# A change to a kernel

A Trainium2 kernel in Tile. Each change is traced through the code before it is run; then its result is given, and at the end why.

## The inputs

From the reference program:

~~~python
D_MODEL = 1024
BATCH = 1
SEQ = 512
DEPTH = 1
GRID_W = 64
CTX_LEN = 256
HEAD_DIM = 64
ATTN_Q_HEADS = 8
ATTN_KV_HEADS = 2
ATTN_GROUP = ATTN_Q_HEADS // ATTN_KV_HEADS
WINDOW = 128
ATTN_BLOCK = 128
ROPE_BASE = 10000.0
DN_HEADS = 8
DN_HEAD_DIM = 64
CONV_W = 3
CHUNK = 64
N_DIR = 2
D_FF = 4 * D_MODEL
EPS = 1e-6
NEG_INF = -1e30
ATTN_WIDTH = ATTN_Q_HEADS * HEAD_DIM
KV_WIDTH = ATTN_KV_HEADS * HEAD_DIM
DN_WIDTH = DN_HEADS * DN_HEAD_DIM
IN_SPLITS = (ATTN_WIDTH, KV_WIDTH, KV_WIDTH, DN_WIDTH, DN_WIDTH, DN_WIDTH, DN_WIDTH,
             N_DIR * DN_HEADS, N_DIR * DN_HEADS, D_MODEL, D_MODEL)
IN_WIDTH = 4 * DN_WIDTH + ATTN_WIDTH + 2 * KV_WIDTH + 2 * N_DIR * DN_HEADS + 2 * D_MODEL
kernel_name = "hybrid_swa_gdn_dit_layer"
_drawn_inputs = setup_inputs
def setup_inputs(seed: int = 0) -> dict:
    key = jax.random.key(seed)
    ks = jax.random.split(key, 24)
    f32 = jnp.float32
    nrm = lambda k, shape, s: jax.random.normal(k, shape, f32) * s
    dt = jnp.exp(jax.random.uniform(ks[12], (DEPTH, N_DIR, DN_HEADS), f32, np.log(1e-3), np.log(1e-1)))
    return {
        "x": nrm(ks[0], (BATCH, SEQ, D_MODEL), 1.0),
        "c": nrm(ks[1], (BATCH, D_MODEL), 1.0),
        "ctx": nrm(ks[2], (BATCH, CTX_LEN, D_MODEL), 1.0),
        "c_ctx": nrm(ks[3], (D_MODEL,), 1.0),
        "w_ada": nrm(ks[4], (DEPTH, D_MODEL, 6 * D_MODEL), 0.5 * D_MODEL ** -0.5),
        "b_ada": nrm(ks[5], (DEPTH, 6 * D_MODEL), 0.02),
        "g_norm1": 1.0 + nrm(ks[6], (DEPTH, D_MODEL), 0.1),
        "w_in": nrm(ks[7], (DEPTH, D_MODEL, IN_WIDTH), D_MODEL ** -0.5),
        "q_norm_g": 1.0 + nrm(ks[8], (DEPTH, HEAD_DIM), 0.1),
        "k_norm_g": 1.0 + nrm(ks[9], (DEPTH, HEAD_DIM), 0.1),
        "attn_sink": nrm(ks[10], (DEPTH, ATTN_Q_HEADS), 0.5),
        "conv_w": nrm(ks[11], (DEPTH, CONV_W, 3 * DN_WIDTH), CONV_W ** -0.5),
        "a_log": jnp.log(jax.random.uniform(ks[13], (DEPTH, N_DIR, DN_HEADS), f32, 1.0, 16.0)),
        "dt_bias": dt + jnp.log(-jnp.expm1(-dt)),
        "dn_norm_g": 1.0 + nrm(ks[14], (DEPTH, DN_HEAD_DIM), 0.1),
        "w_br_attn": nrm(ks[15], (DEPTH, ATTN_WIDTH, D_MODEL), ATTN_WIDTH ** -0.5),
        "w_br_dn": nrm(ks[16], (DEPTH, DN_WIDTH, D_MODEL), DN_WIDTH ** -0.5),
        "w_out": nrm(ks[17], (DEPTH, D_MODEL, D_MODEL), D_MODEL ** -0.5),
        "g_norm2": 1.0 + nrm(ks[18], (DEPTH, D_MODEL), 0.1),
        "w_mlp1": nrm(ks[19], (DEPTH, D_MODEL, D_FF), D_MODEL ** -0.5),
        "w_mlp2": nrm(ks[20], (DEPTH, D_FF, D_MODEL), D_FF ** -0.5),
    }
def setup_inputs(seed=0):
    import zlib
    import numpy as np
    out = dict(_drawn_inputs(seed))
    spreads = {}
    factors = {'ctx': 3.959,
     'g_norm1': 2.722,
     'q_norm_g': 8.0,
     'k_norm_g': 8.0,
     'attn_sink': 8.0,
     'dn_norm_g': 5.387}
    for name, (base, spread) in spreads.items():
        noise = np.random.default_rng([zlib.crc32(name.encode()), seed]).standard_normal(out[name].shape)
        drawn = base * np.exp(spread * noise) if base else spread * noise
        out[name] = __import__('jax').numpy.asarray(drawn.astype(out[name].dtype))
    for name, factor in factors.items():
        out[name] = (out[name] * factor).astype(out[name].dtype)
    return out
~~~

## The kernel

This version passes the check below. Parts that the changes do not touch are left out, as marked.

~~~python
import heapq
import numpy as np
from contextlib import ExitStack
import concourse.bass as bass
import concourse.tile as tile
from concourse import mybir
from concourse._compat import with_exitstack
F32 = mybir.dt.float32
F32R = mybir.dt.float32r
BF16 = mybir.dt.bfloat16
AF = mybir.ActivationFunctionType
ALU = mybir.AluOpType
AX = mybir.AxisListType
PSUM = bass.MemoryType.PSUM
NU = 167
NWR, NWS = 2, 3
WAHEAD = 2
LODMA = 3, 19
FILL = 144, 28, 36, (8, 7, 3)
INV = 2, 12, 18, 0
QTS = 7, 5, 4, 7, 3, 6, 10, 7
CO = 1
LEAD = 0
ATT = 32
NHALF = 3
NONES, NWAIT = 30, 8
AHEAD = 2
LATE = 3
HPAUSE = 2
FPAUSE, CPAUSE = 12, 12
NPL = ()
WEARLY = 0
SIGNAL = 120
ND1 = 3
NGD = 5
P = 128
D = 1024
KT = D // P
SEQ = 512
CTX = 256
TOK = SEQ + CTX
HD = 64
NH = 8
CH = 64
HC = CH // 2
NCC = CTX // CH
NCL = SEQ // CH
NC_ = NCC + NCL
WINDOW = 128
EPS = 1e-6
NEG = -1e30
SET_L, SET_E, SET_S = "natural_log_exp_and_others", "exp_and_others", "silu_and_others"
TABLES = {AF.Ln: [SET_L], AF.Exp: [SET_L, SET_E], AF.Tanh: [SET_E, SET_S], AF.Silu: [SET_S]}
ZP, UP = (0, 0, 1, 1), (0, 1, 0, 1)
UORD, SORD = (0, 3, 1, 2), (0, 2, 1, 3)
UPOS, SPOS = [UORD.index(q) for q in range(4)], [SORD.index(q) for q in range(4)]
T_AK, T_AV, T_AQ, T_AB = 0, 1, 2, 6
T_DK, T_DV, T_DQ, T_DZ = 7, 11, 15, 19
T_GA, T_GD = 23, 31
N_IN = 39
class Buf:
    def __init__(self, arena, start, n, ap):
        self.arena, self.start, self.n, self.ap = arena, start, n, ap
    def __getitem__(self, k):
        return self.ap[k]
    def part(self, o, cols):
        u = self.arena.unit
        return Buf(self.arena, self.start + o // u, cols // u, self.ap[:, o:o + cols])
    def free(self):
        for i in range(self.start, self.start + self.n):
            assert self.arena.used[i]
            self.arena.used[i] = False
class Arena:
    def __init__(self, at, unit, n):
        self.at, self.unit, self.used, self.ptr = at, unit, [False] * n, 0
    def get(self, cols, keep=False):
        n, tot = -(-cols // self.unit), len(self.used)
        order = range(tot - n, -1, -1) if keep else [(self.ptr + i) % tot for i in range(tot)]
        for s in order:
            if s + n <= tot and not any(self.used[s:s + n]):
                break
        else:
            raise MemoryError(f"{cols} columns, {self.used.count(False)} units free")
        self.used[s:s + n] = [True] * n
        if not keep:
            self.ptr = (s + n) % tot
        return Buf(self, s, n, self.at(s * self.unit, cols))
@with_exitstack
def tile_layer(ctx: ExitStack, tc: tile.TileContext, I: dict, out: bass.AP, dbg=None):
    nc = tc.nc
    V, A, G, PE = nc.vector, nc.scalar, nc.gpsimd, nc.tensor
    low = -(-nc._sbuf_addr_for_side("left") // 32) * 32
    base = -(-low // 1024) * 1024
    nc.alloc_sbuf_tensor("arena", [P, NU * 256 + (base - low) // 4], F32, side="left")
    wp = ctx.enter_context(tc.tile_pool(name="wp", bufs=1))
    mats = ctx.enter_context(tc.tile_pool(name="mats", bufs=1))
    const = ctx.enter_context(tc.tile_pool(name="const", bufs=1))
    sb = ctx.enter_context(tc.tile_pool(name="sb", bufs=1))
    ps = ctx.enter_context(tc.tile_pool(name="ps", bufs=1, space=PSUM))
    uid = [0]
    def nm(s):
        uid[0] += 1
        return f"{s}_{uid[0]}"
    mem = Arena(lambda o, n: nc.alloc_sbuf_tensor_at(nm("m"), [P, n], F32, offset=base + o * 4).ap(), 256, NU)
    psum = ps.tile([P, 8 * 512], F32, name="banks")
    banks = Arena(lambda o, n: psum[:, o:o + n], 512, 8)
    def small(shape, name, dt=F32, bufs=4, tag=None):
        return sb.tile(shape, dt, tag=tag or name, bufs=bufs, name=nm(name))
    alloc, bank = mem.get, lambda n=1: banks.get(n * 512)
    def cload(key, shape, pool=const):
        t = pool.tile(list(shape), F32, name=f"c_{key}")
        nc.sync.dma_start(out=t, in_=I[key])
        return t
    def dump(key, ap):
        if dbg is not None and key in dbg:
            nc.sync.dma_start(out=dbg[key], in_=ap)
    r32 = lambda ap: ap.bitcast(F32R)
    f32_ = lambda ap: ap.bitcast(F32)
    bc = lambda ap, n: ap.unsqueeze(2).broadcast_to([ap.shape[0], ap.shape[1], n])
    nosync = mybir.DependencyInfo(mybir.DependencyClass.NoSync, mybir.DependencyReason.DATA)
    actg = {"set": None, "head": None, "ops": []}
    ties = []
    def tie(later, name):
        tc.add_manual_dep(later, name, nosync, reason="order")
        ties.append((later.name, name))
    def act(out_, in_, func, **kw):
        sets = TABLES.get(func)
        if sets and actg["set"] not in sets:
            head = A.preload_act_table_set(sets[0])
            for o in actg["ops"]:
                tie(head.ins, o.name)
            actg.update(set=sets[0], head=head.ins, ops=[head.ins])
        r = A.activation(out_, in_, func, **kw)
        if sets:
            tie(r.ins, actg["head"].name)
            actg["ops"].append(r.ins)
        return r
    cc = cload("cc", [P, KT, 2])
    prm = cload("prm", [P, 188])
    ones = mats.tile([P, P], F32, name="ones")
    V.memset(ones, 1.0)
    epsc = const.tile([P, 1], F32, name="epsc")
    V.memset(epsc, EPS)
    epsc4 = const.tile([P, 1], F32, name="epsc4")
    V.memset(epsc4, 4 * EPS)
    onec = const.tile([P, 1], F32, name="onec")
# ... lines 147 to 152 left out
    qgs = const.tile([P, 1], F32, name="qgs")
# ... lines 154 to 160 left out
    nsink = const.tile([P, 8], F32, name="nsink")
    V.tensor_scalar(nsink, sink, -1.0, None, op0=ALU.mult)
    def follow(later, earlier):
        tie(later.ins, earlier.ins.name)
    def split(src, hi, lo, eng=None):
        A.activation(r32(hi), src, AF.Copy)
        (eng or V).tensor_tensor(r32(lo), src, hi, op=ALU.subtract)
    wb_ = banks.get(512, True)
    for _ in range(NONES):
        PE.matmul(wb_[:, :P], ones, ones, start=True, stop=True)
# ... lines 171 to 175 left out
    bada1 = const.tile([P, KT], F32, name="bada1")
    V.tensor_scalar(bada1, bada[:, 8:16], 1.0, None, op0=ALU.add)
    def ada(kt):
        rp_ = banks.get(512, True)
        for half in range(2):
            wb = alloc(1024)
            nc.sync.dma_start(out=wb.ap, in_=I["wada1"][kt, half])
            for g in range(4):
                last[0] = PE.matmul(rp_[32 * g:32 * g + 32, :256], scond[:, half * 4 + g], wb[:, g * 256:(g + 1) * 256],
                                    start=(half == 0), stop=(half == 1))
            wb.free()
        return rp_
    last = [None]
    xs_, cs_ = alloc(8 * SEQ), alloc(8 * CTX)
    for k2 in range(KT // 2):
        nc.sync.dma_start(out=xs_[:, k2 * 1024:(k2 + 1) * 1024], in_=I["xT"][k2])
    modA = const.tile([P, KT, 2], F32, name="modA")
    modS = const.tile([P, KT, 2], F32, name="modS")
    def columns(kt, rp_):
        rb_ = alloc(256)
        A.activation(rb_.ap, rp_[:, :256], AF.Copy)
        rp_.free()
        mp_ = banks.get(512, True)
        mp = mp_[:, 0:4].rearrange("p (h n) -> p h n", h=2)
        for half in range(2):
            last[0] = PE.matmul(mp[:, half, :], rb_[:, half * P:(half + 1) * P], prm[:, 184:186], start=True, stop=True)
        if kt == 0:
            wb_ = banks.get(512, True)
            for _ in range(NWAIT):
                PE.matmul(wb_[:, :P], ones, rb_[:, :P], start=True, stop=True)
# ... lines 206 to 211 left out
    def wload(src, n=KT, bufs=None, late=False):
        raw = wp.tile([P, KT, P], F32, tag="wr", bufs=NWR, name=nm("wr"))[:, :n]
# ... lines 214 to 216 left out
        else:
            hi, lo = (wp.tile([P, KT, P], F32, tag=t, bufs=NWS, name=nm(t))[:, :n] for t in ("wh", "wl"))
# ... lines 219 to 227 left out
    def load_early():
        bb = alloc(1024), alloc(1024)
        ebufs.extend(bb)
        early.append((wload(I["win"][list(EARLY)[len(early)]], bufs=bb), bank(2)))
    def mm3(acc, w, xs, start=True, stop=True, ks=None):
        ks = list(range(len(xs))) if ks is None else ks
        n = len(ks)
        for i, k in enumerate(ks):
            xhi, xlo = xs[i]
            PE.matmul(acc, w[0][:, k, :], xhi, start=(start and i == 0), stop=False)
            PE.matmul(acc, w[0][:, k, :], xlo, start=False, stop=False)
            r = PE.matmul(acc, w[1][:, k, :], xhi, start=False, stop=(stop and i == n - 1))
        return r
    def modulate(t, src, r, sc, sh, hi, lo, eng=V):
        V.scalar_tensor_tensor(t, src, sc, r, op0=ALU.mult, op1=ALU.mult)
        upper[0] = A.activation(r32(hi), t, AF.Identity, bias=sh)
        eng.scalar_tensor_tensor(r32(lo), t, sh, hi, op0=ALU.add, op1=ALU.subtract)
        return r32(hi), r32(lo)
    rp0 = ada(0)
# ... lines 247 to 254 left out
    def norm1(src, nt, n, r, sq_after=None):
# ... lines 256 to 270 left out
        ss = bank()
        follow(PE.matmul(ss[:, :n], ones, tot[:, :n], start=True, stop=True), last[0])
        tot.free()
        act(r, ss[:, :n], AF.Ln, bias=epsc, scale=1.0 / D)
# ... lines 275 to 278 left out
    def features(kt):
        t = alloc(768)
        o, oc = kt * 1024, kt * 512
        if len(hx) == kt:
            hx.append(modulate(t[:, :512], xt[kt], rx, modA[:, kt, 0:1], modS[:, kt, 0:1],
                               H[:, o:o + 512], H[:, o + 512:o + 1024]))
        if len(normed) == 2:
            hc.append(modulate(t[:, 512:768], ct_[kt], rc, modA[:, kt, 1:2], modS[:, kt, 1:2],
                               HCb[:, oc:oc + 256], HCb[:, oc + 256:oc + 512]))
        t.free()
    def early_x(w, acc, k):
        return mm3(acc[:, :512], w, [hx[k]], start=(k == 0), stop=(k == KT - 1), ks=[k])
    normed = [norm1(xs_, 4, SEQ, rx)]
    follow(w0, normed[0])
# ... lines 293 to 297 left out
    low0 = early_x(*early[0], 0)
    follow(low0, last[0])
    last[0] = low0
    normed.append(norm1(cs_, 2, CTX, rc, hi0))
    for kt in range(KT):
        features(kt)
        if kt + AHEAD < KT:
            columns(kt + AHEAD, ada(kt + AHEAD))
        if len(early) < len(EARLY):
            load_early()
        for (w, acc), k0 in zip(early, EARLY.values()):
            for k in range(kt + 1) if kt == k0 else (kt,):
                if k or acc is not early[0][1]:
                    early_x(w, acc, k)
                mm3(acc[:, 512:768], w, [hc[k]], start=(k == 0), stop=(k == KT - 1), ks=[k])
    for b in ebufs + [xs_, cs_, rstd, scb]:
        b.free()
    ident = cload("ident", [P, P], mats)
    bones = cload("bones", [P, P], mats)
    identb = mats.tile([P, P], BF16, name="identb")
    V.tensor_copy(identb, ident)
    maskb = mats.tile([P, 2, P], BF16, name="maskb")
# ... lines 320 to 323 left out
    cs = alloc(1024, True)
    cost, sint = cs[:, :512], cs[:, 512:]
    nc.sync.dma_start(out=cost, in_=I["cost"])
    nc.sync.dma_start(out=sint, in_=I["sint"])
    selq = cload("selq", [64, 80])
# ... lines 329 to 342 left out
    wq += [(I["wbr"][1, ct], 4) for ct in range(8)] + [(I["wout"][ct], KT) for ct in range(8)]
    wq = [lambda a=a, i=i: wload(*a, late=LODMA[0] <= i < LODMA[1]) for i, a in enumerate(wq)]
    wn = [wq.pop(0)() for _ in range(WAHEAD)]
    def wnext():
        w = wn.pop(0)
        if wq:
            wn.append(wq.pop(0)())
        return w
    def in_tile_steps(ti, with_ctx):
        for (_, e), t in zip(early, EARLY):
            if t == ti:
                return e
        w = wnext()
        acc = bank(2 if with_ctx else 1)
        for k in range(KT):
            mm3(acc[:, :512], w, hx[k:k + 1], start=(k == 0), stop=(k == KT - 1), ks=[k])
            if with_ctx:
                mm3(acc[:, 512:768], w, hc[k:k + 1], start=(k == 0), stop=(k == KT - 1), ks=[k])
            if k < KT - 1:
                yield
        return acc
    def in_tile(ti, with_ctx):
        g = in_tile_steps(ti, with_ctx)
        while True:
            try:
                next(g)
            except StopIteration as e:
                return e.value
    def qk_norm(acc, n, gain, turn=False):
        t = alloc(1024)
        raw, sq = t[:, :n], t[:, 512:512 + n]
# ... lines 374 to 377 left out
        if turn:
            rot = alloc(512)
            V.stream_shuffle(rot.ap, raw, [(i + 16) % 32 for i in range(32)])
            V.tensor_tensor(raw, raw, cost, op=ALU.mult)
            V.tensor_tensor(rot.ap, rot.ap, sint, op=ALU.mult)
            V.tensor_tensor(raw, raw, rot.ap, op=ALU.add)
# ... lines 384 to 390 left out
    Q = [b.ap.rearrange("p (b j t) -> p b j t", b=4, j=4) for b in Qb]
    KH, KLo = [alloc(768, True), alloc(768, True)], [alloc(768, True), alloc(768, True)]
    VS = alloc(1536, True)
    own = [slice(0, 64), slice(64, 128)]
    for kv in range(2):
        G.memset(KLo[kv][own[1 - kv]], 0.0)
    def k_attn():
        acc = yield from in_tile_steps(T_AK, True)
# ... lines 399 to 401 left out
        for src, o in ((t[:, :512], slice(0, 512)), (t2[:, :CTX], slice(512, 768))):
            for kv, r in enumerate(own):
                for r2 in own:
                    A.activation(r32(KH[kv][r2, o]), src[r], AF.Copy)
                V.tensor_tensor(r32(KLo[kv][r, o]), src[r], KH[kv][r, o], op=ALU.subtract)
# ... lines 407 to 409 left out
    def v_attn():
# ... lines 411 to 418 left out
        p3, v3_ = pt[:, :768].rearrange("p (b c) -> p b c", b=6), VS.ap.rearrange("p (b c) -> p b c", b=6)
        for kv, r in enumerate(own):
            o = 128 * kv
            hi, lo = v3_[:, :, o + 64 * kv:o + 64 * kv + 64], v3_[:, :, o + 64 * (1 - kv):o + 64 * (1 - kv) + 64]
# ... lines 423 to 425 left out
    def q_attn(j):
        acc = yield from in_tile_steps(T_AQ + j, False)
        t = qk_norm(acc.ap, SEQ, qgs, True)
        acc.free()
        src = t[:, :512].rearrange("p (b t) -> p b t", b=4)
        for kv, r in enumerate(own):
            split(src[r], Q[kv][r, :, j, :], Q[kv][own[1 - kv], :, j, :])
        t.free()
        yield
    pkd = {}
    def span(qb):
        b0, b1 = max(qb - 1, 0), min(qb + 1, 3)
        nb = b1 - b0 + 1
        return b0, b1, nb, nb * P + CTX
    def scores(qb, kv):
        b0, b1, nb, n = span(qb)
        nl = nb * P
        l0 = 512 - nl
        ks = slice(b0 * P, (b1 + 1) * P)
        pkd[qb, kv] = probs, pks = [], []
        st = small([P, 4, 4], "st", bufs=4)
        nsk = nsink[:, kv * 4:kv * 4 + 4]
        mask = lambda loc: ((loc[:, :P], 0, qb > 0), (loc[:, nl - P:], 1, qb < 3))
        def masked(loc):
            ms = [m for m in mask(loc) if m[2]]
            for m in ms:
                PE.matmul(m[0], identb, maskb[:, m[1], :], start=False, stop=(m is ms[-1]))
        nj = 2 if nb == 2 else 1
        for j in range(0, 4, nj):
            if nb == 2:
                s = bank(2)
                both = lambda t: r32(t.rearrange("p (s k) -> p s k", k=2 * P)[:, b0 // 2:3:2 - b0 // 2])
                for x in range(2):
                    qa, sv = r32(Q[kv][:, qb, j + x, :]), s[:, x * 512:x * 512 + 512]
                    PE.matmul(sv, qa, both(KH[kv].ap), start=True, stop=False)
                    PE.matmul(sv, qa, both(KLo[kv].ap), start=False, stop=False)
                    masked(sv[:, :nl])
                svs = s.ap.rearrange("p (h k) -> p h k", h=2)
            else:
                s = bank(2)
                qa = r32(Q[kv][:, qb, j, :])
                loc, cx = s[:, l0:512], s[:, 512:768]
                PE.matmul(loc, qa, r32(KH[kv][:, ks]), start=True, stop=False)
                PE.matmul(cx, qa, r32(KH[kv][:, 512:]), start=True, stop=False)
                PE.matmul(loc, qa, r32(KLo[kv][:, ks]), start=False, stop=False)
                PE.matmul(cx, qa, r32(KLo[kv][:, 512:]), start=False, stop=True)
                masked(loc)
                svs = s[:, l0:768].rearrange("p (h k) -> p h k", h=1)
            js = slice(j, j + nj)
            V.tensor_reduce(st[:, 0, js], svs, axis=AX.X, op=ALU.max)
            V.scalar_tensor_tensor(st[:, 1, js], st[:, 0, js], -1.0, nsk[:, js], op0=ALU.mult, op1=ALU.min)
            if j % 2 == 0:
                pks.append(alloc(2 * n))
# ... lines 479 to 492 left out
    def outputs(qb, kv):
# ... lines 494 to 496 left out
        cols = [b0 + b for b in range(nb)] + [4, 5]
        last = None
        def values():
            i0, vs, ph = last
            for x, vo in enumerate(vs):
                i = i0 + x
                v = r32(VS[:, vo * 256 + kv * P:vo * 256 + (kv + 1) * P])
                PE.matmul(pv.ap, v, r32(ph[0][:, x * 512:x * 512 + 512]), start=(i == 0), stop=False)
                PE.matmul(pv.ap, v, r32(ph[1][:, x * 512:x * 512 + 512]), start=False, stop=(i == len(cols) - 1))
            for b in ph:
                b.free()
# ... lines 508 to 540 left out
    def weave(*work):
        done = [0] * len(work)
        while True:
            left = [(d / n, i) for i, (d, (_, n)) in enumerate(zip(done, work)) if d < n]
            if not left:
                break
            i = min(left)[1]
            next(work[i][0], None)
            done[i] += 1
    def conv(y, acc, ci):
        n = y.shape[-1]
        w = [cw[:, 3 * ci + j:3 * ci + j + 1] for j in range(3)]
        A.activation(y, acc, AF.Copy, scale=w[1])
        V.scalar_tensor_tensor(y[:, 1:], acc[:, :n - 1], w[0], y[:, 1:], op0=ALU.mult, op1=ALU.add)
        V.scalar_tensor_tensor(y[:, :n - 1], acc[:, 1:], w[2], y[:, :n - 1], op0=ALU.mult, op1=ALU.add)
    def silu2(y, x):
        t = alloc(x.shape[-1])
        act(t.ap, x, AF.Tanh, scale=0.5)
        V.scalar_tensor_tensor(y, t.ap, 1.0, x, op0=ALU.add, op1=ALU.mult)
        t.free()
# ... lines 561 to 575 left out
    nega = const.tile([16, 16], F32, name="nega")[:, :1]
# ... lines 577 to 596 left out
    def kv_tile(ti, ci, dst):
        acc = in_tile(ti, True)
        conv(dst[:, :SEQ], acc[:, :512], ci)
        conv(dst[:, SEQ:TOK], acc[:, 512:768], ci)
        acc.free()
# ... lines 602 to 606 left out
    def col(c):
        return SEQ + c * CH if c < NCC else (c - NCC) * CH
    NM = NC_ * 4
# ... lines 610 to 616 left out
    gtok, btok = (const.tile([P, 2, NM], F32, name=n) for n in ("gtok", "btok"))
# ... lines 618 to 621 left out
    gsp = const.tile([P, 2, 2, NM], F32, name="gsp")
    split(gtok, gsp[:, 0], gsp[:, 1])
    eg = const.tile([P, 5, NM], F32, name="eg")
    eG, tb, tbO = eg[:, 0:2], eg[:, 2:4], eg[:, 4]
    egl = const.tile([P, 2, NM], F32, name="egl")
# ... lines 627 to 638 left out
    bO = const.tile([P, NM], F32, name="bO")
# ... lines 640 to 643 left out
    ED = [alloc(1024, True) for _ in range(2)]
    EO = alloc(1024, True)
    NTO = [alloc(512, True) for _ in range(3)]
# ... lines 647 to 667 left out
        for _ in half_products(kk, gi, kT):
# ... lines 669 to 707 left out
    def fw(src, t):
        V.transpose(mat(t), src.rearrange("p (m i) -> p i m", i=HC))
    def bw(src, t):
        V.transpose(t.rearrange("p (j i) -> p i j", i=HC), src.rearrange("p (m i) -> p i m", i=HC))
    X, X3 = [], []
    def new_x(n):
        b = alloc(1024 * n, True)
        v = b.ap.rearrange("p (n r s) -> p n r s", n=n, s=HC)
        X.append((b, v))
        X3.extend(v[:, i] for i in range(n))
# ... lines 718 to 734 left out
    def back(dst, g, swap):
        V.transpose(dst.rearrange("p m i -> p i m"), X3[g].rearrange("p r s -> p s r") if swap else X3[g])
    def combine(nto, XTf, XRf, XTb, XRb, XAf, XAb, inplace, between=lambda: None):
# ... lines 738 to 748 left out
        XO = bank()
# ... lines 750 to 769 left out
    def strided(ap, *dims):
        return bass.AP(ap.tensor, ap.offset, [list(ap.ap[0]), *map(list, dims)])
# ... lines 772 to 784 left out
    KTM, VTM = [None] * 3, [None] * 3
    qT = []
    def q_tile(q):
        acc = yield from in_tile_steps(T_DQ + q, False)
        qT.append(alloc(SEQ, True))
        conv(qT[q].ap, acc.ap, 0 + q)
        acc.free()
        yield
    def mats():
        for q in range(4):
            l2n(kT[q].ap, 1.0, ((0, SEQ), (SEQ, TOK)), epsc)
            yield
        for gi in range(3):
            yield from chunk_mats(gi)
    def attn_in():
        yield from k_attn()
        for j in range(4):
            yield from q_attn(j)
        yield from v_attn()
# ... lines 804 to 817 left out
    def v_tile(q):
        vT.append(alloc(TOK, True))
        kv_tile(T_DV + q, 8 + q, vT[q])
    pre = []
    def invert_all():
        yield from invert(X[0], lowm.ap)
        pre.append(True)
        lowm.free()
        new_x(2)
        fw(neg[1].ap, X[1][0][:, :1024])
        bw(neg[2].ap, X[1][0][:, 1024:])
        neg[1].free()
        neg[2].free()
        yield
        yield from invert(X[1])
    inv = invert_all()
    def run_inv(n):
        for _ in range(n):
            next(inv, None)
    def seq(*fs):
        for f in fs:
            f()
            yield
# ... lines 841 to 845 left out
    XA = [None, None]
    v64 = lambda ap: ap.rearrange("p (m i) -> p m i", i=CH)
    def silu_v():
        for q in range(4):
            silu2(vT[q].ap, vT[q].ap)
    def to_tokens(dst, src, g):
        dst[g] = alloc(1024, True)
        tok_major(src, dst[g], range(4 * g, 4 * g + 4), ZP if dst is VTM else UP)
# ... lines 854 to 869 left out
        for kind, i in todo:
# ... lines 871 to 889 left out
    def q_tiles():
        for q in range(4):
            yield from q_tile(q)
        for n, _ in enumerate(gate_tiles(gates[:ND1])):
            if n % 3 == 2:
                yield
# ... lines 896 to 905 left out
    for _ in qts:
# ... lines 907 to 925 left out
    modT = const.tile([P, 4, 8], F32, name="modT")
    def late_mod(grp):
        for j in range(8):
            wa = alloc(1024)
            nc.sync.dma_start(out=wa.ap, in_=I["wada2"][grp, j])
            V.scalar_tensor_tensor(wa.ap, wa.ap, 0.5, scr.ap, op0=ALU.mult, op1=ALU.mult, accum_out=modT[:, grp, j:j + 1])
            wa.free()
            if j == 7:
                V.tensor_tensor(modT[:, grp], modT[:, grp], bada[:, 16 + 8 * grp:24 + 8 * grp], op=ALU.add)
            yield
    late = (x for grp in range(4) for x in late_mod(grp))
    late_n = [0]
    def filler():
        yield from br_a()
        yield from gate_tiles(gates[ND1:12 + NGD])
    fill = filler()
    def run_late(n):
        for _ in range(n):
            if late_n[0] < 24:
                late_n[0] += 1
                next(late)
    def run_fill(n):
        for _ in range(n):
            next(fill, None)
# ... lines 950 to 954 left out
    def chain_step(d, step):
        lat = step >= NCC
        c = step if d == 0 else NC_ - 1 - (step - NCC) if lat else NCC - 1 - step
        cl = c - NCC if lat else c
        S, last = state[d], step == NC_ - 1
        m4 = slice(c * 4, c * 4 + 4)
        z = zb[d]
# ... lines 962 to 967 left out
        if S is not None:
            for x, src in enumerate((kT, qT) if lat else (kT,)):
                for q in (0, 2, 1, 3):
                    for a in range(2):
# ... lines 972 to 975 left out
            R = Rb.ap
            V.tensor_tensor(hv2(by2(R)), hv2(zt[:, :, 0:128]), bc2(eG[:, d, m4]), op=ALU.mult)
            V.scalar_tensor_tensor(R, vt, -0.5, R, op0=ALU.mult, op1=ALU.add)
        else:
            R = vt
        yield
        u = zt[:, :, 256:384]
        def place(q):
            o = 512 * (UPOS[q] // 2) + 256 + 64 * (UPOS[q] % 2)
            return slice(o, o + HD)
        for q in (0, 1, 3, 2):
            for a in range(2):
                r = r2[a ^ ZP[q]]
                PE.matmul(z[r2[a ^ UP[q]], place(q)], XA[lat][d][r, (cl * 4 + q) * CH:(cl * 4 + q + 1) * CH],
                          R[r, q * HD:(q + 1) * HD], start=True, stop=True)
        if S is not None:
            Rb.free()
        if not last:
            uk = alloc(256)
            V.tensor_tensor(hv2(by2(uk.ap)), hv2(u), bc2(tb[:, d, m4]), op=ALU.mult)
# ... lines 996 to 1002 left out
        yield
        if not last:
            sn = zt[:, :, 384:512]
            for q in range(4):
# ... lines 1007 to 1022 left out
        if lat:
# ... lines 1024 to 1037 left out
            zqb.free()
    def steps(r):
        for step in r:
            both = [chain_step(d, step) for d in range(2)]
            for _ in range(3):
                for g in both:
                    next(g, None)
                yield
    def rest():
        for q in range(4):
            l2n(qT[q].ap, HD ** -0.5, ((0, SEQ),), epsc4)
            yield
        for g in (1, 2):
            to_tokens(VTM, vT, g)
            yield
        for t in vT:
            t.free()
        for g in (1, 2):
            to_tokens(KTM, kT, g)
            yield
    to_tokens(VTM, vT, 0)
    to_tokens(KTM, kT, 0)
    weave((steps(range(NCC)), 3 * NCC), (inv, 40), (fill, FILL[0]), (rest(), 9))
    for _ in inv:
        pass
# ... lines 1063 to 1085 left out
    IA = [alloc(2048, True), alloc(2048, True)]
# ... lines 1087 to 1094 left out
        for _ in half_products(qq, 1 + g, qT):
# ... lines 1096 to 1121 left out
    ot = ot_.ap.rearrange("p (c q v) -> p c q v", c=NCL, q=4)
    for n, _ in enumerate(steps(range(NCC, NC_))):
        run_fill(FILL[3][n % 3])
        if n % 3 == 1 and n < 3 * NCL // 2:
            run_late(1)
    for _ in fill:
# ... lines 1128 to 1159 left out
    for _ in gate_tiles(gates[12 + NGD:]):
        pass
    H.free()
    Y = [alloc(1024) for _ in range(8)]
# ... lines 1164 to 1184 left out
    def residual(ct, acc, cols):
        x = xn_[ct][:, cols]
        V.scalar_tensor_tensor(x, acc.ap[:, cols], gt1h[:, ct:ct + 1], x, op0=ALU.mult, op1=ALU.add)
        sq = ssq if ct == 0 else alloc(512)
        A.activation(sq[:, cols], x, AF.Square)
        if ct:
            V.tensor_tensor(ssq[:, cols], ssq[:, cols], sq[:, cols], op=ALU.add)
            sq.free()
# ... lines 1193 to 1203 left out
    MH = [[alloc(2048, True) for _ in range(2)] for _ in range(2)]
# ... lines 1205 to 1209 left out
    wfirst = []
    ts = []
    def norm(n):
        cols = halves[n]
        ssx = bank()
        PE.matmul(ssx[:, cols], ones, ssq[:, cols], start=True, stop=True)
        act(rx[:, cols], ssx[:, cols], AF.Ln, bias=epsc, scale=1.0 / D)
        ssx.free()
        act(rx[:, cols], rx[:, cols], AF.Exp, scale=-0.5)
        ts.append(alloc(2048))
        for kt in range(KT):
            modulate(ts[-1][:, kt * 256:kt * 256 + 256], xn_[kt][:, cols], rx[:, cols], mA[:, kt:kt + 1],
                     modT[:, 1, kt:kt + 1], f32_(mh[n][kt][0]), f32_(mh[n][kt][1]))
    first = []
    def load_first():
        for i in range(NHALF):
            bufs = [alloc(1024), alloc(1024)]
            first.append([bufs, wload(I["wm1"][i], bufs=bufs)])
    if WEARLY:
        load_first()
    for n, cols in enumerate(halves):
        for i in range(NHALF):
            if n and i == NHALF - 1:
                norm(0)
            mm3(accs[i][:, cols], wlast[i], cut(ys, cols))
            residual(8 - NHALF + i, accs[i], cols)
    for b in accs:
        b.free()
    if not WEARLY:
        load_first()
    for f in first:
        f.append(bank())
    for n, cols in enumerate(halves):
        for i, (_, w, acc) in enumerate(first):
            mm3(acc[:, cols], w, mh[n])
            if n == i == 0:
# ... lines 1246 to 1250 left out
    class Pair:
        def __init__(self, f):
            self.f, self.w = f, {}
        def parts(self, src, *names):
            n = src.shape[-1]
            hi, lo = alloc(n), alloc(n)
            split(src, hi.ap, lo.ap)
            for i, w in enumerate(names):
                self.w[w] = [b.part(i * 512, 512) for b in (hi, lo)]
        def load1(self):
            raw = [alloc(1024), alloc(1024)]
            for i, r in enumerate(raw):
                nc.sync.dma_start(out=r.ap, in_=I["wm1"][self.f + i].rearrange("p k c -> p (k c)"))
            b11, b21, b12, b22 = [r.part(o, 512) for r in raw for o in (0, 512)]
# ... lines 1265 to 1271 left out
            for b in (t13, b11, b12):
                b.free()
            self.left = b21, b22, t2_
        def load2(self):
            b21, b22, t = self.left
            self.parts(b21.ap, "21")
            self.parts(b22.ap, "22")
            V.tensor_tensor(t.ap, b21.ap, t.ap, op=ALU.subtract)
            self.parts(t.ap, "T4")
            for b in self.left:
                b.free()
        def prod(self, dst, x, w):
            n = 0
            for k in range(4):
                for i, j in ((0, 0), (0, 1), (1, 0)):
                    PE.matmul(dst, r32(self.w[w][i][:, k * P:(k + 1) * P]), xs7[x][k][j], start=(n == 0), stop=(n == 11))
                    n += 1
            for b in self.w.pop(w):
                b.free()
        def first(self):
            x, y = bank(), bank()
            self.o, self.u = alloc(1024), alloc(512)
# ... lines 1294 to 1325 left out
    def combos():
        t1, t2 = ts
        sS = [alloc(1024) for _ in range(4)]
        V.tensor_tensor(sS[2].ap, t1[:, :1024], t2[:, :1024], op=ALU.subtract)
        V.tensor_tensor(sS[1].ap, t2[:, 1024:], sS[2].ap, op=ALU.subtract)
        V.tensor_tensor(sS[0].ap, t2[:, :1024], t2[:, 1024:], op=ALU.add)
        V.tensor_tensor(sS[3].ap, t1[:, 1024:], sS[1].ap, op=ALU.subtract)
        for b in ts:
            b.free()
        sh1 = small([P, 4], "sh1", bufs=1)
        sh2 = modT[:, 1]
        V.tensor_tensor(sh1, sh2[:, 0:4], sh2[:, 4:8], op=ALU.add)
        AS = [alloc(2048, True) for _ in range(4)]
# ... lines 1339 to 1355 left out
    FT = 8
    pairs = [[Pair(hf * FT + f) for f in range(0, FT, 2)] if hf else [] for hf in range(4)]
    for hf in range(4):
        act_, xs = [], []
        for f in range(0 if hf else FT):
            if first:
                bufs, _, acc = first.pop(0)
            else:
                bufs = [alloc(1024), alloc(1024)]
# ... lines 1365 to 1385 left out
        ps_ = pairs[hf]
        for i, p_ in enumerate(ps_):
            p_.first()
            if i:
                p_.load2()
            if i + 1 < len(ps_):
                p_.second()
            if i + 2 < len(ps_):
                ps_[i + 2].load1()
        ws = [w2(0), w2(1)]
        if hf:
            ps_[-1].second()
        accs = [bank(), bank()]
        ks = list(range(FT))
        for cols in (ks[:FT - 2], ks[FT - 2:]):
            for acc, w in zip(accs, ws):
                mm3(acc.ap, w, [xs[k] for k in cols], start=(cols[0] == 0), stop=(cols[-1] == FT - 1), ks=cols)
        for ct in range(8):
            if ct > 1:
                accs.append(bank())
                mm3(accs[ct].ap, w2(ct), xs)
            V.scalar_tensor_tensor(xn_[ct], accs[ct].ap, modT[:, 3, ct:ct + 1], xn_[ct], op0=ALU.mult, op1=ALU.add)
            accs[ct].free()
            if hf == 3:
                nc.sync.dma_start(out=out[ct], in_=xn_[ct])
            if hf < 3 and ct in (3, 5):
                (pairs[hf + 1][0].load1 if ct == 3 else pairs[hf + 1][0].load2)()
        for b in act_:
            b.free()
        if hf < 3:
            pairs[hf + 1][1].load1()
    return ties
class Step:
    RINGS = {"wr": NWR, "wh": NWS, "wl": NWS, "st": 4}
    def __init__(self, ins):
        self.name, self.ins, self.kind = ins.name, ins, type(ins).__name__
        self.eng = str(ins.engine).split(".")[-1]
        outs, ins_ = ([o for o in os if getattr(o, "bass_ap", None) is not None] for os in (ins.outs, ins.ins))
        self.writes, self.reads = (sorted({c for o in os for c in self.cells(o.bass_ap)}) for os in (outs, ins_))
        both = [o.bass_ap for o in outs + ins_]
        shared = [c for c in self.reads if c[0] == "bank"]
        self.writes, self.reads = self.writes + shared, [c for c in self.reads if c not in shared]
        self.tiles = {a.tensor.name: a.tensor.manual_sbuf_range for a in both}
        size = lambda a: int(np.prod([n for _, n in a.ap[1:]]))
        self.cols = max([size(a) for a in both], default=1)
        self.bytes = max([4 * a.ap[0][1] * size(a) for a in both], default=0)
        self.psum = any(o.bass_ap.tensor.name.startswith("banks") for o in ins_)
        if self.kind == "InstMatmult":
            self.tile, self.cols, self.dtype = tuple(ins.tile_size), size(outs[0].bass_ap), str(ins_[0].dtype)
    @staticmethod
    def cells(a):
        t = a.tensor
        if "DRam" in type(t).__name__:
            return []
        row = int(np.prod(list(t.shape)[1:]))
        p0, c0 = divmod(a.offset, row)
        quads = range(p0 // 32, (p0 + a.ap[0][1] - 1) // 32 + 1)
        cols = np.array([c0])
        for s, n in a.ap[1:]:
            cols = np.unique(cols[:, None] + np.arange(n) * s)
        if t.name.startswith("banks"):
            return [("bank", int(b), 0) for b in np.unique(cols // 512)]
        cols = np.unique(cols // HC) if t.manual_sbuf_range else cols
        return [(t.name, int(c), q) for c in cols for q in quads]
    def cost(self):
        n = self.cols
        if self.kind == "InstMatmult":
            if self.dtype.endswith("32r"):
                return max(60, 7 + .43 * n if n < 512 else 226), 300
            if self.dtype.endswith("16"):
                return 60, 200
            if self.tile == (P, P):
                return max(60, 110 if n <= P else 1.68 * n), 400
            return (142 if self.tile[0] == P else 42 if self.tile[1] > HC else 20), 250
        if self.kind == "InstStreamTranspose":
            return 2010, 2100
        if self.eng == "DVE":
            own = 67 + 1.04 * n + 60 * self.psum if n > 8 else 100
            return own, own + 85
        if self.eng == "Activation":
            own = 1290 if "Load" in self.kind else max(195, 36 + .893 * n) + 20 * self.psum
            return own, own + 130
        return 550, 560
def needs(steps, ties):
    at = {s.name: k for k, s in enumerate(steps)}
    before = [set() for _ in steps]
    for later, name in ties:
        before[at[later]].add(at[name])
    users, rings = {}, {tag: [] for tag in Step.RINGS}
    for k, s in enumerate(steps):
        for t in s.tiles:
            tag = t.split("_")[0]
            if tag in rings:
                if t not in users:
                    rings[tag].append(t)
                users.setdefault(t, []).append(k)
    for tag, ts in rings.items():
        for old, new in zip(ts, ts[Step.RINGS[tag]:]):
            before[users[new][0]].update(users[old])
    places = {}
    for k, s in enumerate(steps):
        for t, place in s.tiles.items():
            if place:
                places.setdefault(t, (place, []))[1].append(k)
    for n, (place, ks) in enumerate(list(places.values())):
        gate = len(before)
        before.append(set())
        for (lo, hi), old in list(places.values())[:n]:
            if lo < place[1] and place[0] < hi:
                before[gate].update(k for k in old if k < ks[0])
                for o in (o for o in old if o > ks[0]):
                    before[o].update(k for k in ks if k < o)
                    for k in (k for k in ks if k > o):
                        before[k].add(o)
        for k in ks:
            before[k].add(gate)
    wrote, read = {}, {}
    for k, s in enumerate(steps):
        for c in s.reads:
            if c in wrote:
                before[k].add(wrote[c])
        for c in s.writes:
            before[k].update(read.pop(c, ()))
            if c in wrote:
                before[k].add(wrote[c])
            wrote[c] = k
        for c in s.reads:
            read.setdefault(c, []).append(k)
        before[k].discard(k)
    return before
def arrange(tc, nc, ties):
    steps = [Step(i) for i in nc.cur_bb.bb.instructions if "Boundary" not in type(i).__name__]
    before = needs(steps, ties)
    after, left, ready = [[] for _ in before], [len(b) for b in before], [0.] * len(before)
    for k, b in enumerate(before):
        for p in b:
            after[p].append(k)
    engines = {"PE", "DVE", "Activation", "Pool", "SP"}
    free, links = dict.fromkeys(engines, 0.), {"SP": 0., "Pool": 0.}
    coming, here, last = {e: [] for e in engines}, {e: [] for e in engines}, {}
    def release(ns, at_):
        for n in ns:
            ready[n] = max(ready[n], at_(n))
            left[n] -= 1
            if not left[n]:
                if n < len(steps):
                    heapq.heappush(coming[steps[n].eng], (ready[n], n))
                else:
                    release(after[n], lambda _: ready[n])
    first = [n for n, b in enumerate(before) if not b]
    for n in first:
        left[n] = 1
    release(first, lambda _: 0.)
    order = mybir.DependencyInfo(mybir.DependencyClass.NoSync, mybir.DependencyReason.DATA)
    for _ in steps:
        t, e = min((free[e] if here[e] else max(free[e], coming[e][0][0]), e) for e in engines if here[e] or coming[e])
        while coming[e] and coming[e][0][0] <= t:
            heapq.heappush(here[e], heapq.heappop(coming[e])[1])
        k = heapq.heappop(here[e])
        s = steps[k]
        if "DMA" in s.kind:
            rate, lag = (400., 1000) if e == "SP" else (159., 900)
            links[e] = max(t + lag, links[e]) + s.bytes / rate
            own, end = (350 if e == "SP" else 900), links[e] + 1300
        else:
            own, end = s.cost()
            end += t
        free[e] = t + own
        own_ = "DMA" not in s.kind
        def seen(n):
            same = own_ and n < len(steps) and steps[n].eng == e
            return free[e] if same and e == "PE" else end + 20 if same else end + SIGNAL
        release(after[k], seen)
        if e in last:
            tc.add_manual_dep(s.ins, last[e], order, reason="order")
        last[e] = s.name
def _constants():
    c = {}
    i = np.arange(P)
    c["ident"] = np.eye(P, dtype=np.float32)
    c["bones"] = (i[:, None] // 64 == i[None] // 64).astype(np.float32)
    m = np.zeros((P, 2, P), np.float32)
    m[:, 0] = np.where(i[None] >= i[:, None], 0.0, NEG)
    m[:, 1] = np.where(i[None] <= i[:, None], 0.0, NEG)
    c["masks"] = m.reshape(P, 256)
    nf = HD // 4
    fr = (np.float32(10000.0) ** (-np.arange(nf, dtype=np.float32) / np.float32(nf))).astype(np.float32)
    t = np.arange(SEQ)
    pos = np.stack([t // 64, t % 64]).astype(np.float32)
    f = np.arange(HD)
    ang = pos[f // 32][:, :] * fr[f % 16][:, None]
    sgn = np.where(f % 32 < 16, -1.0, 1.0)[:, None]
    c["cost"] = np.tile(np.cos(ang).astype(np.float32), (2, 1))
    c["sint"] = np.tile((np.sin(ang) * sgn).astype(np.float32), (2, 1))
    l, j = i[:, None], i[None]
    blk, half = l // CH == j // CH, l // HC == j // HC
    first = lambda v: v % CH < HC
    tri = np.zeros((P, 10, P), np.float32)
    for n, cond in enumerate((half & (l > j), half & (l < j), blk & (l <= j), blk & (l >= j), blk & (l > j), blk & (l < j),
                              half & (l > j) & first(j), half & (l < j) & ~first(j),
                              blk & first(j) & ~first(l), blk & ~first(j) & first(l))):
        tri[:, n] = cond
    c["tri"] = tri.reshape(P, 1280)
    l, j = (i % HC)[:, None], np.arange(HC)[None]
    c["mi"] = np.stack([l <= j, l >= j], 1).astype(np.float32)
    c["nmask"] = -np.stack([j >= l, j <= l], 1).astype(np.float32)
    r = np.arange(HC)
    c["lowm"] = np.tile((r[:, None] > r[None]).astype(np.float32).reshape(1, -1), (P, 1))
    return c
def pack(i):
    def blk(w):
        k, n = w.shape
        return np.ascontiguousarray(w.reshape(k // P, P, n // P, P).transpose(2, 1, 0, 3))
    cols = lambda v: v.reshape(-1, P).T
    a = {}
    x, c_, cx, cn = i["x"][0], i["c"][0], i["ctx"][0], i["c_ctx"]
    a["xT"] = np.ascontiguousarray(x.T.reshape(4, 2, P, SEQ).transpose(0, 2, 1, 3).reshape(4, P, 1024))
    a["ctxT"] = np.ascontiguousarray(cx.T.reshape(2, 4, P, CTX).transpose(0, 2, 1, 3).reshape(2, P, 1024))
    a["cc"] = np.ascontiguousarray(np.stack([cols(c_), cols(cn)], -1))
    wa = i["w_ada"][0]
    ka = wa.reshape(KT, P, 6, KT, P)
# ... lines 1607 to 1630 left out
    prm[:, 64] = np.tile(i["q_norm_g"][0], 2)
    prm[:, 65] = np.tile(i["k_norm_g"][0], 2)
    prm[:, 66] = np.tile(i["dn_norm_g"][0], 2)
# ... lines 1634 to 1637 left out
    sel = np.zeros((64, 2, 5, 4, 2), np.float32)
    for n, (kind, places, order) in enumerate(((0, ZP, range(4)), (1, ZP, range(4)), (0, UP, UORD), (1, UP, UORD), (0, (0,) * 4, range(4)))):
        for h in range(2):
            for x, q in enumerate(order):
                for d in range(2):
                    sel[kind * 32 + d * 8 + 2 * q + (h ^ places[q]), h, n, x, d] = 1.0
    a["selq"] = sel.reshape(64, 80)
    prm[:, 145] = -1.0 * (np.arange(P) % CH < HC)
# ... lines 1646 to 1650 left out
def kernel(**inputs):
    import concourse.bacc as bacc
    from concourse.bass_utils import run_bass_kernel_spmd
    arrays = pack({k: np.asarray(v) for k, v in inputs.items()})
    nc = bacc.Bacc("TRN2", target_bir_lowering=False, num_devices=1)
    aps = {k: nc.dram_tensor(f"in_{k}", v.shape, mybir.dt.from_np(v.dtype), kind="ExternalInput").ap()
           for k, v in arrays.items()}
    out = nc.dram_tensor("out_0", (KT, P, SEQ), F32, kind="ExternalOutput").ap()
# ... lines 1659 to 1664 left out
~~~

## The check

Each version is built for the chip and then run in the instruction-level simulator with its race detector on. The run must end, and the outputs must be finite and agree with the reference within bounds. A version can fail by a data race, a semaphore race, a deadlock, NaN or inf, wrong values, a read of memory that it has not written, or a refusal by the build. The simulator fills memory that was never written with NaN and refuses most reads of bytes that still belong to an earlier tile. Tile gives a tile its slot at its first write; tiles of one tag take their slots in the order in which the code first writes them, while other ready work may be reordered; a deadlock over slots is found when the kernel is built.

## Change 1, to the kernel above

~~~diff
--- before.py
+++ after.py
@@ -30,7 +30,7 @@
 FPAUSE, CPAUSE = 12, 12
 NPL = ()
 WEARLY = 0
-SIGNAL = 120
+STICK = 50
 ND1 = 3
 NGD = 5
 P = 128
@@ -1430,8 +1430,11 @@
         self.cols = max([size(a) for a in both], default=1)
         self.bytes = max([4 * a.ap[0][1] * size(a) for a in both], default=0)
         self.psum = any(o.bass_ap.tensor.name.startswith("banks") for o in ins_)
-        if self.kind == "InstMatmult":
+        self.dma = "DMA" in self.kind
+        self.whole = self.kind != "InstMatmult"
+        if not self.whole:
             self.tile, self.cols, self.dtype = tuple(ins.tile_size), size(outs[0].bass_ap), str(ins_[0].dtype)
+            self.whole = self.tile == (P, P)
     @staticmethod
     def cells(a):
         t = a.tensor
@@ -1451,14 +1454,14 @@
         n = self.cols
         if self.kind == "InstMatmult":
             if self.dtype.endswith("32r"):
-                return max(60, 7 + .43 * n if n < 512 else 226), 300
+                return (226 if n == 512 else max(60, 7 + .44 * n)), n * .44 + 175
             if self.dtype.endswith("16"):
-                return 60, 200
-            if self.tile == (P, P):
-                return max(60, 110 if n <= P else 1.68 * n), 400
-            return (142 if self.tile[0] == P else 42 if self.tile[1] > HC else 20), 250
+                return 96, 240
+            if self.whole:
+                return (110, 280) if self.ins.is_transpose else (max(62, 1.72 * n), max(62, 1.72 * n) + 170)
+            return (142, 300) if self.tile[0] == P else (30 if self.tile[1] > HC else 19, 220)
         if self.kind == "InstStreamTranspose":
-            return 2010, 2100
+            return 1950, 2090
         if self.eng == "DVE":
             own = 67 + 1.04 * n + 60 * self.psum if n > 8 else 100
             return own, own + 85
@@ -1482,6 +1485,8 @@
     for tag, ts in rings.items():
         for old, new in zip(ts, ts[Step.RINGS[tag]:]):
             before[users[new][0]].update(users[old])
+        for old, new in zip(ts, ts[1:]):
+            before[users[new][0]].add(users[old][0])
     places = {}
     for k, s in enumerate(steps):
         for t, place in s.tiles.items():
@@ -1513,52 +1518,89 @@
             read.setdefault(c, []).append(k)
         before[k].discard(k)
     return before
+SEEN = {"PE": 54, "DVE": 34, "Activation": 37, "Pool": 60, "SP": 60}
 def arrange(tc, nc, ties):
     steps = [Step(i) for i in nc.cur_bb.bb.instructions if "Boundary" not in type(i).__name__]
     before = needs(steps, ties)
+    order = mybir.DependencyInfo(mybir.DependencyClass.NoSync, mybir.DependencyReason.DATA)
+    last = {}
+    for k in listed(steps, before):
+        s = steps[k]
+        if s.eng in last:
+            tc.add_manual_dep(s.ins, last[s.eng], order, reason="order")
+        last[s.eng] = s.name
+def listed(steps, before, stick=STICK):
+    n = len(steps)
     after, left, ready = [[] for _ in before], [len(b) for b in before], [0.] * len(before)
     for k, b in enumerate(before):
         for p in b:
             after[p].append(k)
-    engines = {"PE", "DVE", "Activation", "Pool", "SP"}
-    free, links = dict.fromkeys(engines, 0.), {"SP": 0., "Pool": 0.}
-    coming, here, last = {e: [] for e in engines}, {e: [] for e in engines}, {}
-    def release(ns, at_):
-        for n in ns:
-            ready[n] = max(ready[n], at_(n))
-            left[n] -= 1
-            if not left[n]:
-                if n < len(steps):
-                    heapq.heappush(coming[steps[n].eng], (ready[n], n))
+    engines = ("PE", "DVE", "Activation", "Pool", "SP")
+    free, links = dict.fromkeys(engines, 0.), {"SP": 3200., "Pool": 0.}
+    free["SP"] = 750.
+    coming, here, out = {e: [] for e in engines}, {e: [] for e in engines}, []
+    flight, whole, cold = [], True, False
+    words, asked = 0, {n: 0. for n in range(3)}
+    def release(ks, at_):
+        for k in ks:
+            ready[k] = max(ready[k], at_(k))
+            left[k] -= 1
+            if not left[k]:
+                if k < n:
+                    heapq.heappush(coming[steps[k].eng], (ready[k], k))
                 else:
-                    release(after[n], lambda _: ready[n])
-    first = [n for n, b in enumerate(before) if not b]
-    for n in first:
-        left[n] = 1
+                    release(after[k], lambda _: ready[k])
+    first = [k for k, b in enumerate(before) if not b]
+    for k in first:
+        left[k] = 1
     release(first, lambda _: 0.)
-    order = mybir.DependencyInfo(mybir.DependencyClass.NoSync, mybir.DependencyReason.DATA)
     for _ in steps:
         t, e = min((free[e] if here[e] else max(free[e], coming[e][0][0]), e) for e in engines if here[e] or coming[e])
         while coming[e] and coming[e][0][0] <= t:
             heapq.heappush(here[e], heapq.heappop(coming[e])[1])
-        k = heapq.heappop(here[e])
+        k = here[e][0]
+        if e == "PE":
+            same = min((x for x in here[e] if steps[x].whole == whole), default=k)
+            if same <= k + stick:
+                k = same
+        here[e].remove(k)
+        heapq.heapify(here[e])
         s = steps[k]
-        if "DMA" in s.kind:
-            rate, lag = (400., 1000) if e == "SP" else (159., 900)
-            links[e] = max(t + lag, links[e]) + s.bytes / rate
-            own, end = (350 if e == "SP" else 900), links[e] + 1300
+        out.append(k)
+        if s.dma and e == "SP":
+            if len(flight) >= 8:
+                t = max(t, flight[-8])
+            links[e] = end = max(t + (2400 if s.bytes > 100000 else 1600), links[e]) + s.bytes / 422
+            flight.append(end)
+            own = 400
+        elif s.dma:
+            links[e] = end = max(t + 2400, links[e]) + s.bytes / 159
+            own = 900
         else:
-            own, end = s.cost()
-            end += t
+            own, lag = s.cost()
+            if e == "PE":
+                one = s.dtype.endswith("32r") or s.dtype.endswith("16") or s.ins.is_transpose
+                words, had = words + (2 if one else 4), words
+                block = int(words / 256 + .55)
+                if block > int(had / 256 + .55):
+                    asked[block] = t + 2350 + min(3000, max(0, links["SP"] - t - 1500))
+                t = max(t, asked.get(int(had / 256 - .6), 0))
+                if s.whole != whole:
+                    t += 92 if whole else 130
+                    cold = whole = s.whole
+                elif cold and whole and s.dtype.endswith("32r"):
+                    t, cold = t + 100, False
+            end = t + lag
         free[e] = t + own
-        own_ = "DMA" not in s.kind
-        def seen(n):
-            same = own_ and n < len(steps) and steps[n].eng == e
-            return free[e] if same and e == "PE" else end + 20 if same else end + SIGNAL
+        def seen(x):
+            if x >= n:
+                return end + 40
+            f = steps[x].eng
+            if not s.dma and f == e:
+                return free[e] if e == "PE" else end + 10
+            return end + SEEN[f]
         release(after[k], seen)
-        if e in last:
-            tc.add_manual_dep(s.ins, last[e], order, reason="order")
-        last[e] = s.name
+    return out
 def _constants():
     c = {}
     i = np.arange(P)
~~~

### Trace

1. The hunks in order.
 - Constants: `SIGNAL` goes and `STICK = 50` comes.
 - `Step.__init__`: adds `self.dma` and `self.whole`; the latter is false only for a matmul whose `tile_size` is not (128, 128).
 - `cost`: other time estimates, and a read of `self.ins.is_transpose`.
 - `needs`: a new edge from the first user of each ring tile to the first user of the next, for tags `wr`, `wh`, `wl`, `st`.
 - `arrange`: the list simulation moves into `listed`, which has new DMA, PE and signal estimates and a "same tile kind" choice on PE; the returned list becomes chains of NoSync edges per engine.
 - No kernel operand, bank, shape, slot count or DMA is altered.

2. What can change on the chip? Only the issue order on each engine, through `tc.add_manual_dep(s.ins, last[s.eng], order, ...)`. The arithmetic and the recorded data accesses come from `tile_layer`, which is untouched. The questions are whether `listed` runs to its end, whether its order agrees with the real dependencies, and whether slots can deadlock.

3. Does every step leave `listed` once? `_` runs `len(steps)` times. `e` is picked among engines with `here[e] or coming[e]`. If `here[e]` is empty, `t >= coming[e][0][0]`, so the `while` moves at least one entry and `here[e][0]` exists. On PE, `same = min(..., default=k)` is an element of `here[e]` or `k`, so `here[e].remove(k)` finds it. `heapify` restores the heap. Take ready PE items {100 (tiled), 130 (whole)} with `whole=True`: `same=130 <= 150`, so 130 goes first. With {100, 200}, 200 > 150 and 100 stays. Either one was already released, so all its predecessors are in `out`. A topological order is preserved.

4. Do gate nodes (indices `>= len(steps)`) survive the move? `n` is now `len(steps)`; `if k < n` separates them. A gate calls `release(after[k], lambda _: ready[k])`; the recursive call has its own `k`, so the lambda reads the gate's value. The comprehension `{n: 0. for n in range(3)}` has its own scope and does not overwrite `n`. `seen(x)` returns `end + 40` for `x >= n` before indexing `steps`. The initial `left[k] = 1` for roots is followed by one decrement. This closes.

5. Can an index or a name be missing?
 - `asked.get(..., 0)` tolerates absent keys. The first matmul has `words=2` or 4 and `had=0`: `int(.56)` is 0, so no block is requested. `int(0-.6)` is 0, present. At 116 words, `int(.453+.55)=1`, and `asked[1]` is set. Words rise by at most 4 and blocks by at most 1, so no block is jumped.
 - `flight[-8]` is guarded by `len(flight) >= 8`.
 - `links["SP"]` exists. A non-DMA SP step falls to `s.cost()`, which ends in `550, 560`.
 - `SEEN` has all five engines used.
 - The printed use of `SIGNAL` is in the removed `seen`; none other is printed.

6. `s.dtype` is read for every PE step, though only `InstMatmult` sets it. The printed PE calls are `PE.matmul` only; any transpose sits in left-out lines. The Trainium skill's tensor-engine page describes a transpose as a MATMUL with the transpose mode on, and it fits the new `is_transpose` field on the same kind of instruction. fp32 loads its weights within matmul, and no printed line issues a separate load. Nothing printed makes another kind, nor shows the attribute missing.

7. The `cost` tuples: the fp32r branch gives `(226 or max(...)), n*.44+175`, two values. The `whole` branch gives `(110, 280)` or a pair. The last line is `(142, 300) if ... else (30 if ... else 19, 220)`, again a pair. Every branch unpacks into `own, lag`. All are finite numbers, and they steer only order.

8. Can the new ring edges close a cycle? `rings[tag]` is filled at first use in program order, so for `wh_a, wh_b` the new edge goes from a lower index to a higher one. The older edge, all users of tile i before the first user of tile i+3 (`wh`) or i+2 (`wr`), stays. Could one step be first user of both? `before[k].discard(k)` removes a self edge. Address gates take `k < ks[0]`, and the crossing updates take `k < o` or `k > o`; cell edges come from earlier writers and readers. All run forward.

9. A possible exception is a tie: `follow(w0, normed[0])`, where `w0` is set in left-out lines and may be traced before `normed[0]`. Suppose it is a load or split of the first weight. If it is the load, the new edges would then also hold later `wr` tiles behind it. A cycle needs `norm1` to depend on a ring tile. Its printed inputs are `xs_`, `ones`, `tot`, `epsc` and the bank, with `last[0]` an ada or column matmul, whose weights come from `alloc(1024)` and `prm`. None lies in a ring, so the printed lines form no cycle.

10. Slots, by hand: `wh_0, wh_1, wh_2` are first written in that order. `wh_3` waits for every user of `wh_0` and now also for the first write of `wh_2`. At `wh_3`'s turn `wh_0` is finished, so among the three slots one is free. A middle tile n has tiles up to n-3 finished; the last is the same. Without the new edges a changed heuristic could write tile 5 before tile 4; the added loop forbids that. `st` has bufs 4 and ring 4, and `wr` has 2 and 2. Since each engine chain is cut from one global order that respects these edges, the chains cannot wait on each other over slots.

11. Does the PE preference break accumulation? `Step` puts every access of a bank in `writes` under `("bank", b, 0)`, with the line `self.writes + shared`. Two matmuls into one bank therefore keep program order: in `scores`, `loc` start, `cx` start and their later parts stay in sequence within each bank. A reader by Scalar or Vector keeps its place too, and so does the next owner of a bank. The PSUM page's `first_mm` clearing rule acts per bank and quadrant, so interleaving other banks is harmless. Different row tiles in one bank, as in `chain_step`, keep their relative order. The page warns that row tiles can collide; here `z[r2[a ^ UP[q]], ...]` uses the same sequence, but tighter neighbours could appear if work between them moves. The printed `for a in range(2)` pairs are already traced back to back. This leaves a small residue, not a fault.

12. Activation tables: `tie(head.ins, o.name)` and `tie(r.ins, head.name)` are in `ties` and thus in `before`; no Exp can move across a table load. Arena reuse is covered by the gates, and data waits come from the traced accesses, not from these NoSync edges.

13. Weighing: no wait was removed, since the old order edges carried no synchronisation either. The riskiest new behaviour is PE taking a later ready matmul up to 50 steps ahead. It is closed by selection only from `here[e]`, plus bank cells and the ring loop. The residue is the unseen kinds of PE instruction and the `w0` tie. The forecast is that it passes.

Verdict before the run: it passes the check (chance of passing: 90 in 100).

### Result

The version passed the check.

## Why change 1 passed

A near version deadlocked:

~~~text
DeadlockException: Deadlock detected!
  line 1699, in kernel: with tile.TileContext(nc) as tc:
~~~

From that version to this one:

~~~diff
--- before.py
+++ after.py
@@ -1486,4 +1486,6 @@
         for old, new in zip(ts, ts[Step.RINGS[tag]:]):
             before[users[new][0]].update(users[old])
+        for old, new in zip(ts, ts[1:]):
+            before[users[new][0]].add(users[old][0])
     places = {}
     for k, s in enumerate(steps):
~~~

The easiest place to break was the order in which ring tiles are first written. `arrange` chains each engine's instructions in the order that `listed` returns, and the check's rule is that tiles of one tag take slots in the order the code first writes them. The older loop `for old, new in zip(ts, ts[Step.RINGS[tag]:])` only makes a tile wait for the users of the tile one ring size earlier. For `wh`, with three slots, it leaves neighbouring tiles free to swap their first writes.

With the new estimates and the PE choice under `stick`, such a swap can enter the chain. The chain then wants the later tile first while the slot order wants the earlier one, and neither can proceed.

The added loop `for old, new in zip(ts, ts[1:])`, with `before[users[new][0]].add(users[old][0])`, orders each pair of neighbours. `listed` releases a step only after all its `before` entries, so every chain respects that order.

The near version differs only in lacking these two lines, and its build reports `DeadlockException: Deadlock detected!` at `with tile.TileContext(nc) as tc:`. The message names no tile or tag, so the swapped pair is not known; `wr`, `wh`, `wl` and `st` are the candidates.

The trace in hindsight. The forecast was right. Step 10 decided it: it names the swap of first writes that the added loop forbids, and the near version's deadlock bears this out. Its example, "write tile 5 before tile 4", is possible under the older edges alone, since `wh` tile 5 waits for tile 2 and tile 4 for tile 1. Steps 6 and 9 rested on left-out lines, the transposes and the assignment of `w0`; the passing result settles that neither stops this build. It also settles for the simulator the residue in step 11 about row tiles; on a chip that stays not run.

To carry over. When a scheduler's order is pinned per engine over Tile pools, check that it keeps the first writes of one tag's tiles in code order between neighbours, and not only between tiles one ring size apart.
